# A change to a kernel

A Trainium2 kernel in Tile for eight cores. Each change is traced through the code before it is run; then its result is given, and at the end why.

## The inputs

From the reference program:

~~~python
D_MODEL = 2048
BATCH = 1
SEQ = 256
DEPTH = 2
HEAD_DIM = 128
N_HEADS = D_MODEL // HEAD_DIM
BRANCH_WIDTH = N_HEADS * HEAD_DIM
DSWA_PATTERNS = ((128, 1), (512, 4), (2048, 16))
N_GROUPS = 3
DSWA_QBLOCK = 128
MOBA_BLOCK = 256
MOBA_TOPK = 3
MOBA_QCHUNK = 16
N_MIXERS = 2
N_A = (DEPTH + 1) // 2
N_B = DEPTH // 2
A_IN_WIDTH = (3 * N_GROUPS + 1) * BRANCH_WIDTH
B_IN_WIDTH = 4 * BRANCH_WIDTH
EPS = 1e-6
NEG = -1e30
kernel_name = "hybrid_dilated_moba_adaln_trunk"
_drawn_inputs = setup_float32
def setup_float32(seed: int = 0) -> dict:
    key = jax.random.key(0)
    ks = jax.random.split(key, 10)
    f32 = jnp.float32
    x = jax.random.normal(ks[0], (BATCH, SEQ, D_MODEL), f32)
    c = jax.random.normal(ks[1], (BATCH, D_MODEL), f32)
    norm_w = 1.0 + 0.02 * jax.random.normal(ks[2], (DEPTH, D_MODEL), f32)
    mod_w = jax.random.normal(ks[3], (DEPTH, D_MODEL, 3 * D_MODEL), f32) * (0.5 * D_MODEL ** -0.5)
    mod_b = 0.02 * jax.random.normal(ks[4], (DEPTH, 3 * D_MODEL), f32)
    a_w_in = jax.random.normal(ks[5], (N_A, D_MODEL, A_IN_WIDTH), f32) * D_MODEL ** -0.5
    a_w_out = jax.random.normal(ks[6], (N_A, BRANCH_WIDTH, D_MODEL), f32) * BRANCH_WIDTH ** -0.5
    b_w_in = jax.random.normal(ks[7], (N_B, D_MODEL, B_IN_WIDTH), f32) * D_MODEL ** -0.5
    b_w_out = jax.random.normal(ks[8], (N_B, BRANCH_WIDTH, D_MODEL), f32) * BRANCH_WIDTH ** -0.5
    final_norm_w = 1.0 + 0.02 * jax.random.normal(ks[9], (D_MODEL,), f32)
    return {"x": x, "c": c, "norm_w": norm_w, "mod_w": mod_w, "mod_b": mod_b,
            "a_w_in": a_w_in, "a_w_out": a_w_out, "b_w_in": b_w_in, "b_w_out": b_w_out,
            "final_norm_w": final_norm_w}
def setup_float32(seed=0):
    import zlib
    import numpy as np
    out = dict(_drawn_inputs(seed))
    spreads = {}
    factors = {'norm_w': 8.0, 'mod_b': 4.903, 'final_norm_w': 2.791}
    for name, (base, spread) in spreads.items():
        noise = np.random.default_rng([zlib.crc32(name.encode()), seed]).standard_normal(out[name].shape)
        drawn = base * np.exp(spread * noise) if base else spread * noise
        out[name] = __import__('jax').numpy.asarray(drawn.astype(out[name].dtype))
    for name, factor in factors.items():
        out[name] = (out[name] * factor).astype(out[name].dtype)
    return out
def setup_inputs():
    return {k: jnp.asarray(v).astype(jnp.bfloat16) for k, v in setup_float32(0).items()}
~~~

## The kernel

This version passes the check below.

~~~python
import numpy as np
import concourse.bass as bass
from concourse import mybir
BF = mybir.dt.bfloat16
F32 = mybir.dt.float32
F16 = mybir.dt.float16
FR = mybir.dt.float32r
ET = mybir.EngineType
WINDOW = 5
ALU = mybir.AluOpType
ACTF = mybir.ActivationFunctionType
AX = mybir.AxisListType
P = 128
S = 256
D = 2048
KT = D // P
SCALE = 128 ** -0.5
EPS = 1e-6
ALL = ("core_a", "core_b", "hbm")
def input_shard_spec():
    return {
        "a_w_out": (None, None, ALL),
        "b_w_out": (None, None, ALL),
        "final_norm_w": (ALL,),
    }
def _tables():
    q = np.arange(P)[:, None]
    k = np.arange(P)[None, :]
    big = np.float32(-1e32)
    def tab(dist, ok):
        return np.where(ok, -dist.astype(np.float32), big).astype(np.float32)
    d0 = q - k
    d1 = q + P - k
    cols = []
    for dil in (1, 4, 16):
        cols.append(tab(d0, (d0 >= 0) & (d0 % dil == 0)))
    for dil, win in ((1, 128), (4, 512), (16, 2048)):
        cols.append(tab(d1, (d1 <= win) & (d1 % dil == 0)))
        cols.append(tab(d0, (d0 >= 0) & (d0 % dil == 0)))
    cols.append(tab(d0, d0 >= 0))
    cols.append(tab(d1, d1 >= 0))
    cols.append(tab(d0, d0 >= 0))
    table = np.concatenate(cols, axis=1).astype(np.float32)
    slopes = np.exp2(-8.0 * np.arange(1, 17, dtype=np.float32) / 16).astype(np.float32)
    import ml_dtypes
    return table.astype(ml_dtypes.bfloat16), np.tile(slopes[None, :] / SCALE, (P, 1)).astype(np.float32)
def kernel(tc, ins, outs):
    nc = tc.nc
    out = outs[0]
    G = [list(range(8))]
    x_d, c_d, nw_d, mw_d, mb_d = ins["x"], ins["c"], ins["norm_w"], ins["mod_w"], ins["mod_b"]
    awi, awo, bwi, bwo, fw_d = ins["a_w_in"], ins["a_w_out"], ins["b_w_in"], ins["b_w_out"], ins["final_norm_w"]
    table_np, slopes_np = _tables()
    tab_d = nc.inline_tensor(table_np, "bias_table")
    slp_d = nc.inline_tensor(slopes_np, "slope_table")
    idn_d = nc.inline_tensor(np.eye(P, dtype=np.float32), "ident_table")
    pid = nc.partition_id()
    mine = bass.ds(pid * 256, 256)
    with (
        tc.sbuf_pool(name="cst", bufs=1) as cst,
        tc.sbuf_pool(name="wts", bufs=1) as wts,
        tc.sbuf_pool(name="act", bufs=1) as act,
        tc.sbuf_pool(name="rcv", bufs=1) as rcv,
        tc.sbuf_pool(name="wrk", bufs=2) as wrk,
        tc.psum_pool(name="ps", bufs=1) as ps,
    ):
        def acc(shape, dt=F32, name="acc"):
            return ps.tile(shape, dt, tag="acc", bufs=3, name=name)
        def misc(shape, dt=F32, name="misc"):
            return ps.tile(shape, dt, tag="misc", bufs=2, name=name)
        m1r = [rcv.tile([P, 8, 2, n], F32, name=f"m1r{n}") for n in (4, 12)]
        s1r = rcv.tile([P, 8, 2], F32, name="s1r")
        oa = [rcv.tile([P, 8, S], F16, name=f"oa{h}") for h in range(2)]
        xa = [rcv.tile([P, 8, S + 2], F16, name=f"xa{h}") for h in range(2)]
        ssr = rcv.tile([P, 8, 2], F32, name="ssr")
        bufs = [*m1r, s1r, *oa, *xa, ssr]
        with tc.collective(replica_groups=G, shared_outs=[b[:] for b in bufs], sems=12) as cc, tc.manual_schedule(engines={ET.PE, ET.Pool, ET.SP}):
            sems = list(cc.sems)
            def gather(dst, src, pat="R p f -> S p R f"):
                sem = sems.pop(0)
                inc = cc.remote_dma_broadcast_einops(dst, src, remote_sem=sem, repeat=pat)
                cc.wait_inc(sem, inc, acquire=[dst])
            loads = []
            def ld(dst, src):
                ins = nc.sync.dma_start(out=dst, in_=src)
                if len(loads) >= WINDOW:
                    tc.add_manual_dep(ins.ins, loads[-WINDOW].ins.name, mybir.DependencyInfo(mybir.DependencyClass.Sync, mybir.DependencyReason.DATA), reason="load window")
                loads.append(ins)
            c2 = cst.tile([KT, P], BF, name="c2")
            nc.scalar.dma_start(out=c2[:], in_=c_d[:, :].rearrange("o (t p) -> (o t) p", p=P))
            idf = cst.tile([P, P], F32, name="idf")
            nc.scalar.dma_start(out=idf[:], in_=idn_d[:, :])
            prm = cst.tile([P, P], BF, name="prm")
            xt = [act.tile([P, D], BF, tag="T4", bufs=4, name=f"x{t}") for t in range(2)]
            for t in range(2):
                ld(xt[t][:], x_d[0, t * P:(t + 1) * P, :])
            xnT = [act.tile([P, 8, S], BF, tag="T4", bufs=4, name=f"xnT{i}") for i in range(2)]
            mw0 = mw_d[0].rearrange("(t p) n -> p t n", p=P)[:, bass.ds(pid * 2, 2)]
            mod0 = [wts.tile([P, 2, 2, n], BF, tag=f"M{i}", name=f"mod0{i}") for i, n in enumerate((512, 1536))]
            def load_mod0(i, t, a):
                lo, n = ((0, 512), (512, 1536))[i]
                ld(mod0[i][:, t, a], mw0[:, t, a * D + lo:a * D + lo + n])
            awv = awi[0].rearrange("(kt p) (a n) -> p kt a n", p=P, a=10)
            wqk = {}
            def load_wqk(k):
                if k % 2 == 0:
                    wqk[k // 2] = wts.tile([P, 2, 6, 256], BF, tag="W", bufs=6, name="wqk")
                for qk in range(2):
                    ld(wqk[k // 2][:, k % 2, qk::2], awv[:, k, qk:9:3, mine])
            for t in range(2):
                for a in range(2):
                    load_mod0(0, t, a)
            ld(prm[0:96, :], mb_d[:, :].rearrange("l (t p) -> (l t) p", p=P))
            ld(prm[96:128, :], nw_d[:, :].rearrange("l (t p) -> (l t) p", p=P))
            for k in range(2):
                load_wqk(k)
            for t in range(2):
                for a in range(2):
                    load_mod0(1, t, a)
            for k in range(2, KT):
                load_wqk(k)
            early = tc.manual_schedule(engines={ET.Activation, ET.DVE})
            early.__enter__()
            onf = cst.tile([P, P], F32, name="onf")
            nc.vector.memset(onf[:], 1.0)
            mhalf = cst.tile([P, 2], F32, name="mhalf")
            nc.gpsimd.memset(mhalf[:], -0.5)
            onb = cst.tile([P, 1], BF, name="onb")
            nc.vector.memset(onb[:], 1.0)
            ss = cst.tile([P, 2, 2], F32, name="ss")
            nc.vector.memset(ss[:], 0.0)
            idb = cst.tile([P, P], BF, name="idb")
            nc.vector.tensor_copy(idb[:], idf[:])
            idh = cst.tile([P, P], F16, name="idh")
            nc.vector.tensor_copy(idh[:], idf[:])
            cth = wrk.tile([KT, P], F32, tag="f", bufs=5, name="cth")
            nc.scalar.activation(out=cth[:], in_=c2[:], func=ACTF.Tanh, scale=0.5)
            chf = wrk.tile([KT, P], F32, tag="f", bufs=5, name="chf")
            nc.vector.tensor_scalar(out=chf[:], in0=c2[:], scalar1=0.5, scalar2=None, op0=ALU.mult)
            cs = wrk.tile([KT, P], F32, tag="f", bufs=5, name="cs")
            nc.vector.scalar_tensor_tensor(out=cs[:], in0=cth[:], scalar=1.0, in1=chf[:], op0=ALU.add, op1=ALU.mult)
            cps = misc([P, KT], F32, "cps")
            nc.tensor.transpose(cps[:], cs[:], idf[0:KT, 0:KT])
            cond = cst.tile([P, KT, 2], F16, name="cond")
            nc.vector.tensor_copy(cond[:, :, 0], cps[:])
            nc.vector.tensor_tensor(out=cond[:, :, 1], in0=cps[:], in1=cond[:, :, 0], op=ALU.subtract)
            condo = cst.tile([P, 2, 2], F16, name="condo")
            nc.vector.tensor_copy(condo[:], cond[:, bass.ds(pid * 2, 2)])
            hT = act.tile([P, KT, S], F16, name="hT")
            junk = hT[:].rearrange("p k s -> p (k s)")
            tps = [acc([P, 8, S], BF, f"tp{i}") for i in range(2)]
            nc.scalar.activation(out=junk[:, 0:1024], in_=xt[0][:, 0:1024], func=ACTF.Square, accum_out=ss[:, 0, 0:1])
            for t in range(2):
                for k in range(KT):
                    nc.tensor.transpose(tps[k // 8][:, k % 8, t * P:(t + 1) * P], xt[t][:, k * P:(k + 1) * P], idb[:])
            prt = cst.tile([P, P], F32, name="prt")
            nc.scalar.activation(out=junk[:, 2048:3072], in_=xt[1][:, 0:1024], func=ACTF.Square, accum_out=ss[:, 1, 0:1])
            for t in range(2):
                nc.vector.tensor_tensor_reduce(out=junk[:, 2048 * t + 1024:2048 * t + 2048], in0=xt[t][:, 1024:2048], in1=xt[t][:, 1024:2048], scale=1.0, scalar=0.0, op0=ALU.mult, op1=ALU.add, accum_out=ss[:, t, 1:2])
            g0 = cst.tile([P, KT], F32, name="g0")
            s0c = cst.tile([P, KT], F32, name="s0c")
            def mod0_send(i):
                n = (4, 12)[i]
                mp = misc([P, 2, n, 2], F32, f"mp{i}")
                for a in range(2):
                    for j in range(n):
                        for t in range(2):
                            nc.tensor.matmul(mp[:, a, j], lhsT=mod0[i][:, t, a, j * P:(j + 1) * P], rhs=condo[:, t], start=t == 0, stop=t == 1)
                m1s = cst.tile([P, 2, n], F32, name=f"m1s{i}")
                nc.vector.tensor_reduce(out=m1s[:], in_=mp[:], axis=AX.X, op=ALU.add)
                gather(m1r[i][:].rearrange("p r a n -> p r (a n)"), m1s[:].rearrange("p a n -> p (a n)"))
            def mod0_recv(i):
                lo, n = ((0, 4), (4, 12))[i]
                mv = cst.tile([P, 2, n], F32, name=f"m1v{i}")
                nc.vector.tensor_reduce(out=mv[:], in_=m1r[i][:].rearrange("p r a n -> p a n r"), axis=AX.X, op=ALU.add)
                pv = prt[:, 0:32].rearrange("p (a n) -> p a n", a=2)[:, :, lo:lo + n]
                nc.vector.tensor_tensor(out=mv[:], in0=mv[:], in1=pv, op=ALU.add)
                nc.vector.scalar_tensor_tensor(out=g0[:, lo:lo + n], in0=mv[:, 1], scalar=1.0, in1=prt[:, 96 + lo:96 + lo + n], op0=ALU.add, op1=ALU.mult)
                nc.vector.tensor_copy(s0c[:, lo:lo + n], mv[:, 0])
            def xT_copy(q):
                nc.vector.tensor_copy(xnT[q // 2][:, q % 2 * 4:q % 2 * 4 + 4], tps[q // 2][:, q % 2 * 4:q % 2 * 4 + 4])
            r1 = cst.tile([P, 2], F32, name="r1")
            nc.vector.tensor_reduce(out=r1[:], in_=ss[:], axis=AX.X, op=ALU.add)
            nc.vector.tensor_scalar(out=r1[:], in0=r1[:], scalar1=1.0 / D, scalar2=EPS, op0=ALU.mult, op1=ALU.add)
            nc.gpsimd.tensor_tensor(out=r1[:], in0=r1[:], in1=mhalf[:], op=ALU.pow)
            mod0_send(0)
            xT_copy(0)
            def spread(r, name):
                rb = misc([P, S], F32, f"ps_{name}")
                for t in range(2):
                    nc.tensor.matmul(rb[:, t * P:(t + 1) * P], lhsT=r[:, t:t + 1].to_broadcast([P, P]), rhs=idf[:], start=True, stop=True)
                w = cst.tile([P, S], F32, name=name)
                nc.scalar.copy(out=w[:], in_=rb[:])
                return w
            r1b = spread(r1, "r1b")
            pps = misc([P, P], BF, "pps")
            nc.tensor.transpose(pps[:], prm[:], idb[:])
            nc.scalar.copy(out=prt[:], in_=pps[:])
            for q in range(1, 4):
                xT_copy(q)
            slp = cst.tile([P, 2], F32, name="slp")
            ld(slp[:], slp_d[:, bass.ds(pid * 2, 2)])
            tab = act.tile([P, 1536], BF, tag="T4", bufs=4, name="tab")
            ld(tab[:], tab_d[:, :])
            zw = []
            for i in range(2):
                w = act.tile([P, 8, 256], BF, tag="T4", bufs=4, name=f"zw{i}")
                zw.append(w)
                ld(w[:], awv[:, 8 * i:8 * i + 8, 9, mine])
            wv = []
            for k in range(KT):
                w = wts.tile([P, 3, 256], BF, tag="V", bufs=16, name="wv")
                wv.append(w)
                ld(w[:], awv[:, k, 2:9:3, mine])
            def convert(k):
                res = []
                for j in range(2):
                    w = wts.tile([P, 3, 256], FR, tag="wr", bufs=5, name="wr")
                    s = wqk[k // 2][:, k % 2, 3 * j:3 * j + 3]
                    if j == 0:
                        nc.vector.tensor_copy(w[:], s)
                    else:
                        nc.scalar.copy(out=w[:, 0], in_=s[:, 0])
                        nc.gpsimd.tensor_copy(w[:, 1:3], s[:, 1:3])
                    res.append(w)
                return res
            qkp = [acc([P, 2, 2, S], F32, f"qkp{g}") for g in range(3)]
            bias = [cst.tile([P, 1536], F32, name=f"bias{h}") for h in range(2)]
            wrs = {0: convert(0)}
            mod0_recv(0)
            for k in range(KT):
                h32 = wrk.tile([P, S], F32, tag="f", bufs=5, name="h32")
                nc.vector.scalar_tensor_tensor(out=h32[:], in0=xnT[k // 8][:, k % 8], scalar=g0[:, k:k + 1], in1=r1b[:], op0=ALU.mult, op1=ALU.mult)
                hr = wrk.tile([P, S], FR, tag="hr", bufs=3, name="hr")
                nc.scalar.activation(out=hr[:], in_=h32[:], func=ACTF.Identity, bias=s0c[:, k:k + 1])
                nc.scalar.activation(out=hT[:, k], in_=h32[:], func=ACTF.Identity, bias=s0c[:, k:k + 1])
                if k + 1 < KT and k + 1 not in wrs:
                    wrs[k + 1] = convert(k + 1)
                wr = wrs.pop(k)
                for b in range(6):
                    g, qk = b // 2, b % 2
                    for h in range(2):
                        nc.tensor.matmul(qkp[g][:, qk, h], lhsT=wr[b // 3][:, b % 3, h * P:(h + 1) * P], rhs=hr[:], start=k == 0 and h == 0, stop=k == KT - 1 and h == 1)
                if k == 1:
                    mod0_send(1)
                if k == 3:
                    mod0_recv(1)
                if k in (11, 13):
                    h = (k - 11) // 2
                    nc.scalar.activation(out=bias[h][:], in_=tab[:], func=ACTF.Copy, scale=slp[:, h:h + 1])
            early.__exit__(None, None, None)
            mvec = [mw_d[l].rearrange("(kt p) n -> p kt n", p=P)[:, :, bass.ds(pid * 256 + off, 256)] for l, off in ((0, 4096), (1, 0), (1, 2048), (1, 4096))]
            mr = {}
            def load_mr(i):
                w = wts.tile([P, 12, 256], BF, tag="W", bufs=6, name="mr")
                mr[i] = w
                u = 12 * i
                while u < min(12 * i + 12, 64):
                    n = min(16 - u % 16, 12 * i + 12 - u)
                    ld(w[:, u - 12 * i:u - 12 * i + n], mvec[u // 16][:, u % 16:u % 16 + n])
                    u += n
            for i in range(4):
                load_mr(i)
            xs = act.tile([P, 2, 256], BF, name="xs")
            ld(xs[:], x_d[0].rearrange("(t p) n -> p t n", p=P)[:, :, mine])
            fwb = cst.tile([P, 256], BF, name="fwb")
            ld(fwb[:], fw_d[:].unsqueeze(0).to_broadcast([P, 256]))
            woa = wts.tile([P, KT, 256], BF, tag="M1", name="woa")
            for i in range(2):
                ld(woa[:, 8 * i:8 * i + 8], awo[0].rearrange("(kt p) n -> p kt n", p=P)[:, 8 * i:8 * i + 8])
            bwv = bwi[0].rearrange("(kt p) (a n) -> p kt a n", p=P, a=4)
            wb = {}
            for k in [2 * r + ct for ct in range(2) for r in range(8)]:
                wb[k] = wts.tile([P, 4, 256], BF, tag="V", bufs=16, name="wb")
                ld(wb[k][:], bwv[:, k, :, mine])
            wob = []
            for i in range(2):
                w = wts.tile([P, 8, 256], BF, tag="W", bufs=6, name="wob")
                wob.append(w)
                ld(w[:], bwo[0].rearrange("(kt p) n -> p kt n", p=P)[:, 8 * i:8 * i + 8])
            for i in range(4, 6):
                load_mr(i)
            zp = misc([P, 2, S], F32, "zpA")
            def z_proj(ks):
                for k in ks:
                    for h in range(2):
                        nc.tensor.matmul(zp[:, h], lhsT=zw[k // 8][:, k % 8, h * P:(h + 1) * P], rhs=hT[:, k], start=k == 0 and h == 0, stop=k == KT - 1 and h == 1)
            z_proj(range(KT))
            qkT, qkL = [], []
            for g in range(3):
                w = act.tile([P, 2, 2, S], F16, tag="qkT", bufs=3, name=f"qkT{g}")
                wl = act.tile([P, 2, 2, S], F16, tag="qkL", bufs=3, name=f"qkL{g}")
                for a in range(2):
                    nc.scalar.copy(out=w[:, a], in_=qkp[g][:, a])
                    nc.vector.tensor_tensor(out=wl[:, a], in0=qkp[g][:, a], in1=w[:, a], op=ALU.subtract)
                qkT.append(w)
                qkL.append(wl)
            def softmax(sp, bias_ap, n, name):
                sb = act.tile([P, n], F32, tag="T4", bufs=4, name=f"sb_{name}")
                mx = wrk.tile([P, 1], F32, tag="mx", name=f"mx_{name}")
                nc.vector.tensor_tensor_reduce(out=sb[:], in0=sp, in1=bias_ap, scale=1.0, scalar=-3.0e38, op0=ALU.add, op1=ALU.max, accum_out=mx[:])
                nm = wrk.tile([P, 1], F32, tag="nm", name=f"nm_{name}")
                nc.vector.tensor_scalar(out=nm[:], in0=mx[:], scalar1=-SCALE, scalar2=None, op0=ALU.mult)
                sm = wrk.tile([P, 1], F32, tag="sm", name=f"sm_{name}")
                pe = wrk.tile([P, n], F16, tag=f"pe{n}", name=f"pe_{name}")
                nc.scalar.activation(out=pe[:], in_=sb[:], func=ACTF.Exp, bias=nm[:], scale=SCALE, accum_out=sm[:])
                rs = wrk.tile([P, 1], F32, tag="rs", name=f"rs_{name}")
                nc.vector.reciprocal(rs[:], sm[:])
                nc.vector.tensor_scalar(out=pe[:], in0=pe[:], scalar1=rs[:], scalar2=None, op0=ALU.mult)
                return pe
            def attention_probs(q, k, ng, boff, h, name):
                def scores(dst, g, qs, ks):
                    pairs = [(a, b) for a in range(len(q(g))) for b in range(len(k(g))) if a + b < 2]
                    for i, (a, b) in enumerate(pairs):
                        nc.tensor.matmul(dst, lhsT=q(g)[a][:, qs], rhs=k(g)[b][:, ks], start=i == 0, stop=i == len(pairs) - 1)
                s0 = misc([P, ng * P], F32, f"s0{name}")
                for g in range(ng):
                    scores(s0[:, g * P:(g + 1) * P], g, slice(0, P), slice(0, P))
                p0 = softmax(s0[:], bias[h][:, boff:boff + ng * P], ng * P, f"a{name}")
                s1 = acc([P, ng * S], F32, f"s1{name}")
                for g in range(ng):
                    scores(s1[:, g * S:(g + 1) * S], g, slice(P, S), slice(0, S))
                p1 = softmax(s1[:], bias[h][:, boff + ng * P:boff + 3 * ng * P], ng * S, f"b{name}")
                return p0, p1
            def transpose_probs(p0, p1, ng, name):
                tp = acc([P, ng, 3, P], F16, f"tp{name}")
                for g in range(ng):
                    nc.tensor.transpose(tp[:, g, 0], p0[:, g * P:(g + 1) * P], idh[:])
                    nc.tensor.transpose(tp[:, g, 1], p1[:, g * S:g * S + P], idh[:])
                    nc.tensor.transpose(tp[:, g, 2], p1[:, g * S + P:(g + 1) * S], idh[:])
                w = wrk.tile([P, ng, 3, P], F16, tag=f"pT{ng}", name=f"pT{name}")
                nc.scalar.copy(out=w[:], in_=tp[:])
                return w
            def attention_out(pT, v, ng, name):
                op = misc([P, S], F32, f"op{name}")
                for g in range(ng):
                    nc.tensor.matmul(op[:], lhsT=v(g, 0), rhs=pT[:, g, 0:2].rearrange("p a b -> p (a b)"), start=g == 0, stop=False)
                for g in range(ng):
                    nc.tensor.matmul(op[:, P:S], lhsT=v(g, 1), rhs=pT[:, g, 2], start=False, stop=g == ng - 1)
                return op
            th = act.tile([P, 2, S], F32, tag="qkL", bufs=3, name="thA")
            nc.scalar.activation(out=th[:], in_=zp[:], func=ACTF.Tanh, scale=0.5)
            sz = wrk.tile([P, 2, S], F32, tag="z2", bufs=1, name="szA")
            nc.vector.scalar_tensor_tensor(out=sz[:], in0=th[:], scalar=1.0, in1=zp[:], op0=ALU.add, op1=ALU.mult)
            vps = []
            def v_proj(ks):
                for k in ks:
                    if k == 0:
                        vps.extend(acc([P, 768], F32, f"vp{t}") for t in range(2))
                    for t in range(2):
                        lhs = hT[:, k, t * P:(t + 1) * P]
                        nc.tensor.matmul(vps[t][:, 0:512], lhsT=lhs, rhs=wv[k][:, 0:2], start=k == 0, stop=k == KT - 1)
                        nc.tensor.matmul(vps[t][:, 512:768], lhsT=lhs, rhs=wv[k][:, 2], start=k == 0, stop=k == KT - 1)
            def probs_a(h):
                return attention_probs(lambda g: (qkT[g][:, 0, h], qkL[g][:, 0, h]), lambda g: (qkT[g][:, 1, h], qkL[g][:, 1, h]), 3, 0, h, f"A{h}")
            pa, pTa = [probs_a(0)], []
            v_proj(range(0, 4))
            pa.append(probs_a(1))
            v_proj(range(4, 10))
            pTa.append(transpose_probs(*pa[0], 3, "A0"))
            v_proj(range(10, 13))
            pTa.append(transpose_probs(*pa[1], 3, "A1"))
            v_proj(range(13, 16))
            va = [act.tile([P, 3, 256], F16, name=f"va{t}") for t in range(2)]
            nc.scalar.copy(out=va[0][:], in_=vps[0][:].rearrange("p (g n) -> p g n", g=3))
            nc.vector.tensor_copy(va[1][:], vps[1][:].rearrange("p (g n) -> p g n", g=3))
            for h in range(2):
                op = attention_out(pTa[h], lambda g, t, h=h: va[t][:, g, h * P:(h + 1) * P], 3, f"A{h}")
                go = wrk.tile([P, S], F16, tag="b", bufs=4, name=f"goA{h}")
                nc.vector.scalar_tensor_tensor(out=go[:], in0=op[:], scalar=0.5, in1=sz[:, h], op0=ALU.mult, op1=ALU.mult)
                gather(oa[h][:], go[:])
            own = cst.tile([P, 4, 2], F32, name="own")
            def own_mod(lo, hi):
                mp2 = misc([P, hi - lo, 2, 2], F32, f"mp2{lo}")
                for v in range(lo, hi):
                    for ct in range(2):
                        for k in range(KT):
                            u = 16 * v + k
                            nc.tensor.matmul(mp2[:, v - lo, ct], lhsT=mr[u // 12][:, u % 12, ct * P:(ct + 1) * P], rhs=cond[:, k], start=k == 0, stop=k == KT - 1)
                nc.vector.tensor_reduce(out=own[:, lo:hi], in_=mp2[:], axis=AX.X, op=ALU.add)
                for v in range(lo, hi):
                    nc.vector.tensor_tensor(out=own[:, v], in0=own[:, v], in1=prt[:, bass.ds(pid * 2 + 32 + 16 * v, 2)], op=ALU.add)
            own_mod(0, 3)
            gather(s1r[:], own[:, 1])
            g1 = cst.tile([P, 2], F32, name="g1")
            nc.vector.scalar_tensor_tensor(out=g1[:], in0=own[:, 2], scalar=1.0, in1=prt[:, bass.ds(pid * 2 + 112, 2)], op0=ALU.add, op1=ALU.mult)
            xsp = misc([P, 2, S], BF, "xsp")
            for ct in range(2):
                for t in range(2):
                    nc.tensor.transpose(xsp[:, ct, t * P:(t + 1) * P], xs[:, t, ct * P:(ct + 1) * P], idb[:])
            xsT = act.tile([P, 2, S], BF, name="xsT")
            nc.vector.tensor_copy(xsT[:], xsp[:])
            x1T, sq = [], []
            for ct in range(2):
                yp = misc([P, S], F32, f"ypA{ct}")
                for h in range(2):
                    for r in range(8):
                        nc.tensor.matmul(yp[:], lhsT=woa[:, 2 * r + h, ct * P:(ct + 1) * P], rhs=oa[h][:, r], start=h == 0 and r == 0, stop=h == 1 and r == 7)
                w = act.tile([P, S], F32, name=f"x1T{ct}")
                nc.vector.scalar_tensor_tensor(out=w[:], in0=yp[:], scalar=own[:, 0, ct:ct + 1], in1=xsT[:, ct], op0=ALU.mult, op1=ALU.add)
                x1T.append(w)
                xg = wrk.tile([P, S], F16, tag="b", bufs=4, name=f"xg{ct}")
                nc.vector.scalar_tensor_tensor(out=xg[:], in0=w[:], scalar=g1[:, ct:ct + 1], in1=r1b[:], op0=ALU.mult, op1=ALU.mult)
                gather(xa[ct][:, :, 0:S], xg[:])
                w2 = wrk.tile([P, S], BF, tag="b", bufs=4, name=f"sq{ct}")
                nc.scalar.activation(out=w2[:], in_=w[:], func=ACTF.Square)
                sq.append(w2)
            ssp = misc([P, 2], F32, "ssp")
            for t in range(2):
                for ct in range(2):
                    nc.tensor.matmul(ssp[:, t:t + 1], lhsT=sq[ct][:, t * P:(t + 1) * P], rhs=onb[:], start=ct == 0, stop=ct == 1)
            sss = cst.tile([P, 2], F32, name="sss")
            nc.vector.tensor_copy(sss[:], ssp[:])
            gather(ssr[:], sss[:])
            s1b = cst.tile([P, KT], F16, name="s1b")
            nc.vector.tensor_copy(s1b[:], s1r[:].rearrange("p r c -> p (r c)"))
            bp = misc([P, 3, 2], F32, "bp")
            for ai, a in enumerate((0, 2, 3)):
                for h in range(2):
                    for k in range(KT):
                        nc.tensor.matmul(bp[:, ai, h:h + 1], lhsT=wb[k][:, a, h * P:(h + 1) * P], rhs=s1b[:, k:k + 1], start=k == 0, stop=k == KT - 1)
            bsh = cst.tile([P, 3, 2], F32, name="bsh")
            nc.vector.tensor_copy(bsh[:], bp[:])
            bzh = cst.tile([P, 2], F32, name="bzh")
            nc.vector.tensor_scalar(out=bzh[:], in0=bsh[:, 2], scalar1=0.5, scalar2=None, op0=ALU.mult)
            qkb = acc([P, 2, 2, S], F32, "qkb")
            for ct in range(2):
                for r in range(8):
                    for qk in range(2):
                        for h in range(2):
                            nc.tensor.matmul(qkb[:, qk, h], lhsT=wb[2 * r + ct][:, qk, h * P:(h + 1) * P], rhs=xa[ct][:, r, 0:S], start=ct == 0 and r == 0 and h == 0, stop=ct == 1 and r == 7 and h == 1)
            r2 = cst.tile([P, 2], F32, name="r2")
            nc.vector.tensor_reduce(out=r2[:], in_=ssr[:].rearrange("p r j -> p j r"), axis=AX.X, op=ALU.add)
            nc.vector.tensor_scalar(out=r2[:], in0=r2[:], scalar1=1.0 / D, scalar2=EPS, op0=ALU.mult, op1=ALU.add)
            nc.gpsimd.tensor_tensor(out=r2[:], in0=r2[:], in1=mhalf[:, 0:2], op=ALU.pow)
            ir1 = cst.tile([P, 2], F32, name="ir1")
            nc.vector.reciprocal(ir1[:], r1[:])
            nc.vector.tensor_tensor(out=r2[:], in0=r2[:], in1=ir1[:], op=ALU.mult)
            r2b = spread(r2, "r2b")
            qkT1 = act.tile([P, 2, 2, S], F16, tag="qkL", bufs=3, name="qkT1")
            for h in range(2):
                w = wrk.tile([P, S], F32, tag="f", bufs=5, name=f"qr{h}")
                nc.vector.tensor_tensor(out=w[:], in0=qkb[:, 0, h], in1=r2b[:], op=ALU.mult)
                nc.scalar.activation(out=qkT1[:, 0, h], in_=w[:], func=ACTF.Identity, bias=bsh[:, 0, h:h + 1])
                nc.vector.tensor_tensor(out=qkT1[:, 1, h], in0=qkb[:, 1, h], in1=r2b[:], op=ALU.mult)
            vb = []
            def vb_proj(t):
                vp = acc([P, 256], F32, f"vbp{t}")
                for ct in range(2):
                    for r in range(8):
                        nc.tensor.matmul(vp[:], lhsT=xa[ct][:, r, t * P:(t + 1) * P], rhs=wb[2 * r + ct][:, 2], start=ct == 0 and r == 0, stop=ct == 1 and r == 7)
                w = act.tile([P, 256], F16, tag="qkL", bufs=3, name=f"vb{t}")
                nc.scalar.activation(out=w[:], in_=vp[:], func=ACTF.Copy, scale=r2[:, t:t + 1])
                vb.append(w)
            def zb_proj(h):
                zq = acc([P, S], F32, f"zpB{h}")
                for ct in range(2):
                    for r in range(8):
                        nc.tensor.matmul(zq[:], lhsT=wb[2 * r + ct][:, 3, h * P:(h + 1) * P], rhs=xa[ct][:, r, 0:S], start=ct == 0 and r == 0, stop=ct == 1 and r == 7)
                zr = wrk.tile([P, S], F32, tag="f", bufs=5, name=f"zrB{h}")
                nc.vector.tensor_tensor(out=zr[:], in0=zq[:], in1=r2b[:], op=ALU.mult)
                t1 = wrk.tile([P, S], F32, tag="f", bufs=5, name=f"thB{h}")
                nc.scalar.activation(out=t1[:], in_=zr[:], func=ACTF.Tanh, scale=0.5, bias=bzh[:, h:h + 1])
                zz = wrk.tile([P, S], F32, tag="f", bufs=5, name=f"zzB{h}")
                nc.vector.tensor_scalar(out=zz[:], in0=zr[:], scalar1=bsh[:, 2, h:h + 1], scalar2=0.5, op0=ALU.add, op1=ALU.mult)
                w = act.tile([P, S], F32, name=f"szB{h}")
                nc.vector.scalar_tensor_tensor(out=w[:], in0=t1[:], scalar=1.0, in1=zz[:], op0=ALU.add, op1=ALU.mult)
                return w
            def finish_head(h):
                pT = transpose_probs(*pb[h], 1, f"B{h}")
                op = attention_out(pT, lambda g, t, h=h: vb[t][:, h * P:(h + 1) * P], 1, f"B{h}")
                go = wrk.tile([P, S], F16, tag="b", bufs=4, name=f"goB{h}")
                nc.vector.scalar_tensor_tensor(out=go[:], in0=op[:], scalar=bsh[:, 1, h:h + 1], in1=szb[h][:], op0=ALU.add, op1=ALU.mult)
                gather(oa[h][:], go[:])
            vb_proj(0)
            pb = [attention_probs(lambda g, h=h: (qkT1[:, 0, h],), lambda g, h=h: (qkT1[:, 1, h],), 1, 1152, h, f"B{h}") for h in range(2)]
            vb_proj(1)
            szb = [zb_proj(0)]
            finish_head(0)
            szb.append(zb_proj(1))
            finish_head(1)
            own_mod(3, 4)
            x1p = misc([P, 2, 256], F32, "x1p")
            for t in range(2):
                for ct in range(2):
                    nc.tensor.transpose(x1p[:, t, ct * P:(ct + 1) * P], x1T[ct][:, t * P:(t + 1) * P], idf[:])
            x1k = act.tile([P, 2, 256], F32, tag="qkT", bufs=3, name="x1k")
            nc.scalar.copy(out=x1k[:], in_=x1p[:])
            gp = misc([P, 256], F32, "gp")
            for ct in range(2):
                dg = wrk.tile([P, P], F32, tag="dg", name=f"dgg{ct}")
                nc.vector.tensor_scalar(out=dg[:], in0=idf[:], scalar1=own[:, 3, ct:ct + 1], scalar2=None, op0=ALU.mult)
                nc.tensor.matmul(gp[:, ct * P:(ct + 1) * P], lhsT=onf[:], rhs=dg[:], start=True, stop=True)
            gb = act.tile([P, 256], F32, name="gb")
            nc.scalar.copy(out=gb[:], in_=gp[:])
            yt = [misc([P, 256], F32, f"ypB{t}") for t in range(2)]
            for h in range(2):
                for t in range(2):
                    for r in range(8):
                        nc.tensor.matmul(yt[t][:], lhsT=oa[h][:, r, t * P:(t + 1) * P], rhs=wob[r // 4][:, 2 * (r % 4) + h], start=h == 0 and r == 0, stop=h == 1 and r == 7)
            fr = [xa[t][:].bitcast(BF) for t in range(2)]
            for t in range(2):
                w = wrk.tile([P, 256], F32, tag="f", bufs=5, name=f"yg{t}")
                nc.vector.tensor_tensor(out=w[:], in0=yt[t][:], in1=gb[:], op=ALU.mult)
                x2 = wrk.tile([P, 256], F32, tag="f", bufs=5, name=f"x2{t}")
                nc.vector.tensor_tensor(out=x2[:], in0=w[:], in1=x1k[:, t], op=ALU.add)
                junk = wrk.tile([P, 256], BF, tag="b", bufs=4, name=f"jk{t}")
                xw = act.tile([P, 258], BF, name=f"xw{t}")
                nc.scalar.activation(out=junk[:], in_=x2[:], func=ACTF.Square, accum_out=xw[:, 256:258].bitcast(F32))
                nc.vector.tensor_tensor(out=xw[:, 0:256], in0=x2[:], in1=fwb[:], op=ALU.mult)
                gather(fr[t].bitcast(mybir.dt.uint16), xw[:].bitcast(mybir.dt.uint16))
            for t in range(2):
                r3 = wrk.tile([P, 1], F32, tag="r3", name=f"r3{t}")
                nc.vector.tensor_reduce(out=r3[:], in_=fr[t][:, :, 256:258].bitcast(F32).rearrange("p r j -> p (r j)"), axis=AX.X, op=ALU.add)
                nc.vector.tensor_scalar(out=r3[:], in0=r3[:], scalar1=1.0 / D, scalar2=EPS, op0=ALU.mult, op1=ALU.add)
                nc.gpsimd.tensor_tensor(out=r3[:], in0=r3[:], in1=mhalf[:, 0:1], op=ALU.pow)
                fo = act.tile([P, 8, 256], BF, tag="T4", bufs=4, name=f"fo{t}")
                nc.vector.tensor_scalar(out=fo[:], in0=fr[t][:, :, 0:256], scalar1=r3[:], scalar2=None, op0=ALU.mult)
                nc.sync.dma_start(out=out[0, t * P:(t + 1) * P, :], in_=fo[:].rearrange("p r n -> p (r n)"))
~~~

## The check

Each version is built for the chip and then run in the instruction-level simulator with its race detector on. The run must end, and the outputs must be finite and agree with the reference within bounds. A version can fail by a data race, a semaphore race, a deadlock, NaN or inf, wrong values, a read of memory that it has not written, or a refusal by the build. The simulator fills memory that was never written with NaN and refuses most reads of bytes that still belong to an earlier tile. Tile gives a tile its slot at its first write; tiles of one tag take their slots in the order in which the code first writes them, while other ready work may be reordered; a deadlock over slots is found when the kernel is built. The race detector takes semaphore waits and drains, with what follows from them, as order. Queue order serves between TensorE's matmuls and transposes, except in the row-tile case below; on another engine it does not order a compute instruction's write after an earlier compute instruction's read, whatever the distance. It also counts as data races, when nothing orders them, two engines on one PSUM bank and 32-partition quadrant, reads included; two matmuls from different row tiles of one tiling mode into one bank and quadrant; and two Pool instructions in which different Q7 cores both read or both write the same 16 partitions, the cores being counted from each operand's start partition. A wait on an engine's compute instruction covers its earlier compute instructions. Most reads of SBUF or PSUM bytes last written under another tensor's name are refused, padding included.

## Change 1, to the kernel above

~~~diff
--- before.py
+++ after.py
@@ -6,7 +6,7 @@
 F16 = mybir.dt.float16
 FR = mybir.dt.float32r
 ET = mybir.EngineType
-WINDOW = 5
+IN_FLIGHT = 1050 * 1024
 ALU = mybir.AluOpType
 ACTF = mybir.ActivationFunctionType
 AX = mybir.AxisListType
@@ -68,57 +68,59 @@
             return ps.tile(shape, dt, tag="acc", bufs=3, name=name)
         def misc(shape, dt=F32, name="misc"):
             return ps.tile(shape, dt, tag="misc", bufs=2, name=name)
-        m1r = [rcv.tile([P, 8, 2, n], F32, name=f"m1r{n}") for n in (4, 12)]
+        m1r = [rcv.tile([P, 8, 2, n], F32, name=f"m1r{n}") for n in (4, 4, 8)]
         s1r = rcv.tile([P, 8, 2], F32, name="s1r")
         oa = [rcv.tile([P, 8, S], F16, name=f"oa{h}") for h in range(2)]
         xa = [rcv.tile([P, 8, S + 2], F16, name=f"xa{h}") for h in range(2)]
         ssr = rcv.tile([P, 8, 2], F32, name="ssr")
         bufs = [*m1r, s1r, *oa, *xa, ssr]
-        with tc.collective(replica_groups=G, shared_outs=[b[:] for b in bufs], sems=12) as cc, tc.manual_schedule(engines={ET.PE, ET.Pool, ET.SP}):
+        with tc.collective(replica_groups=G, shared_outs=[b[:] for b in bufs], sems=13) as cc, tc.manual_schedule(engines={ET.PE, ET.Pool, ET.SP}):
             sems = list(cc.sems)
             def gather(dst, src, pat="R p f -> S p R f"):
                 sem = sems.pop(0)
                 inc = cc.remote_dma_broadcast_einops(dst, src, remote_sem=sem, repeat=pat)
                 cc.wait_inc(sem, inc, acquire=[dst])
             loads = []
-            def ld(dst, src):
+            def order(ins, on, why):
+                tc.add_manual_dep(ins.ins, on.ins.name, mybir.DependencyInfo(mybir.DependencyClass.Sync, mybir.DependencyReason.DATA), reason=why)
+            def ld(dst, src, after=None):
                 ins = nc.sync.dma_start(out=dst, in_=src)
-                if len(loads) >= WINDOW:
-                    tc.add_manual_dep(ins.ins, loads[-WINDOW].ins.name, mybir.DependencyInfo(mybir.DependencyClass.Sync, mybir.DependencyReason.DATA), reason="load window")
-                loads.append(ins)
+                loads.append((ins, 2 * int(np.prod(dst.shape))))
+                total = 0
+                for prev, size in reversed(loads):
+                    total += size
+                    if total > IN_FLIGHT and prev is not ins:
+                        order(ins, prev, "load window")
+                        break
+                if after is not None:
+                    order(ins, after, "send first")
+            idf = cst.tile([P, P], F32, name="idf")
+            nc.scalar.dma_start(out=idf[:], in_=idn_d[:, :])
             c2 = cst.tile([KT, P], BF, name="c2")
             nc.scalar.dma_start(out=c2[:], in_=c_d[:, :].rearrange("o (t p) -> (o t) p", p=P))
-            idf = cst.tile([P, P], F32, name="idf")
-            nc.scalar.dma_start(out=idf[:], in_=idn_d[:, :])
             prm = cst.tile([P, P], BF, name="prm")
             xt = [act.tile([P, D], BF, tag="T4", bufs=4, name=f"x{t}") for t in range(2)]
             for t in range(2):
-                ld(xt[t][:], x_d[0, t * P:(t + 1) * P, :])
+                for a in range(2):
+                    ld(xt[t][:, a * 1024:a * 1024 + 1024], x_d[0, t * P:(t + 1) * P, a * 1024:a * 1024 + 1024])
             xnT = [act.tile([P, 8, S], BF, tag="T4", bufs=4, name=f"xnT{i}") for i in range(2)]
             mw0 = mw_d[0].rearrange("(t p) n -> p t n", p=P)[:, bass.ds(pid * 2, 2)]
-            mod0 = [wts.tile([P, 2, 2, n], BF, tag=f"M{i}", name=f"mod0{i}") for i, n in enumerate((512, 1536))]
-            def load_mod0(i, t, a):
-                lo, n = ((0, 512), (512, 1536))[i]
-                ld(mod0[i][:, t, a], mw0[:, t, a * D + lo:a * D + lo + n])
+            COLS = ((0, 512), (512, 512), (1024, 1024))
+            mod0 = [wts.tile([P, 2, 2, n], BF, tag=f"M{i}", name=f"mod0{i}") for i, (lo, n) in enumerate(COLS)]
+            def load_mod0(i, after=None):
+                lo, n = COLS[i]
+                for t in range(2):
+                    for a in range(2):
+                        ld(mod0[i][:, t, a], mw0[:, t, a * D + lo:a * D + lo + n], after)
             awv = awi[0].rearrange("(kt p) (a n) -> p kt a n", p=P, a=10)
             wqk = {}
-            def load_wqk(k):
+            def load_wqk(k, after=None):
                 if k % 2 == 0:
                     wqk[k // 2] = wts.tile([P, 2, 6, 256], BF, tag="W", bufs=6, name="wqk")
                 for qk in range(2):
-                    ld(wqk[k // 2][:, k % 2, qk::2], awv[:, k, qk:9:3, mine])
-            for t in range(2):
-                for a in range(2):
-                    load_mod0(0, t, a)
-            ld(prm[0:96, :], mb_d[:, :].rearrange("l (t p) -> (l t) p", p=P))
-            ld(prm[96:128, :], nw_d[:, :].rearrange("l (t p) -> (l t) p", p=P))
-            for k in range(2):
-                load_wqk(k)
-            for t in range(2):
-                for a in range(2):
-                    load_mod0(1, t, a)
-            for k in range(2, KT):
-                load_wqk(k)
+                    ld(wqk[k // 2][:, k % 2, qk::2], awv[:, k, qk:9:3, mine], after if qk == 0 else None)
+            load_mod0(0)
+            load_wqk(0)
             early = tc.manual_schedule(engines={ET.Activation, ET.DVE})
             early.__enter__()
             onf = cst.tile([P, P], F32, name="onf")
@@ -133,6 +135,13 @@
             nc.vector.tensor_copy(idb[:], idf[:])
             idh = cst.tile([P, P], F16, name="idh")
             nc.vector.tensor_copy(idh[:], idf[:])
+            warm = cst.tile([P, 512], BF, name="warm")
+            nc.vector.memset(warm[:], 0.0)
+            def keep_warm(n):
+                wp = misc([P, 512], F32, "warm")
+                for i in range(n):
+                    nc.tensor.matmul(wp[:], lhsT=warm[:, 0:P], rhs=warm[:], start=True, stop=True)
+            keep_warm(6)
             cth = wrk.tile([KT, P], F32, tag="f", bufs=5, name="cth")
             nc.scalar.activation(out=cth[:], in_=c2[:], func=ACTF.Tanh, scale=0.5)
             chf = wrk.tile([KT, P], F32, tag="f", bufs=5, name="chf")
@@ -159,18 +168,20 @@
                 nc.vector.tensor_tensor_reduce(out=junk[:, 2048 * t + 1024:2048 * t + 2048], in0=xt[t][:, 1024:2048], in1=xt[t][:, 1024:2048], scale=1.0, scalar=0.0, op0=ALU.mult, op1=ALU.add, accum_out=ss[:, t, 1:2])
             g0 = cst.tile([P, KT], F32, name="g0")
             s0c = cst.tile([P, KT], F32, name="s0c")
+            sent = []
             def mod0_send(i):
-                n = (4, 12)[i]
+                n = (4, 4, 8)[i]
                 mp = misc([P, 2, n, 2], F32, f"mp{i}")
                 for a in range(2):
                     for j in range(n):
                         for t in range(2):
                             nc.tensor.matmul(mp[:, a, j], lhsT=mod0[i][:, t, a, j * P:(j + 1) * P], rhs=condo[:, t], start=t == 0, stop=t == 1)
                 m1s = cst.tile([P, 2, n], F32, name=f"m1s{i}")
-                nc.vector.tensor_reduce(out=m1s[:], in_=mp[:], axis=AX.X, op=ALU.add)
+                red = nc.vector.tensor_reduce(out=m1s[:], in_=mp[:], axis=AX.X, op=ALU.add)
+                sent.append(red)
                 gather(m1r[i][:].rearrange("p r a n -> p r (a n)"), m1s[:].rearrange("p a n -> p (a n)"))
             def mod0_recv(i):
-                lo, n = ((0, 4), (4, 12))[i]
+                lo, n = ((0, 4), (4, 4), (8, 8))[i]
                 mv = cst.tile([P, 2, n], F32, name=f"m1v{i}")
                 nc.vector.tensor_reduce(out=mv[:], in_=m1r[i][:].rearrange("p r a n -> p a n r"), axis=AX.X, op=ALU.add)
                 pv = prt[:, 0:32].rearrange("p (a n) -> p a n", a=2)[:, :, lo:lo + n]
@@ -184,6 +195,16 @@
             nc.vector.tensor_scalar(out=r1[:], in0=r1[:], scalar1=1.0 / D, scalar2=EPS, op0=ALU.mult, op1=ALU.add)
             nc.gpsimd.tensor_tensor(out=r1[:], in0=r1[:], in1=mhalf[:], op=ALU.pow)
             mod0_send(0)
+            load_wqk(1, sent[0])
+            load_wqk(2)
+            load_mod0(1)
+            ld(prm[0:96, :], mb_d[:, :].rearrange("l (t p) -> (l t) p", p=P))
+            ld(prm[96:128, :], nw_d[:, :].rearrange("l (t p) -> (l t) p", p=P))
+            for k in range(3, 6):
+                load_wqk(k)
+            load_mod0(2)
+            for k in range(6, KT):
+                load_wqk(k)
             xT_copy(0)
             def spread(r, name):
                 rb = misc([P, S], F32, f"ps_{name}")
@@ -206,7 +227,8 @@
             for i in range(2):
                 w = act.tile([P, 8, 256], BF, tag="T4", bufs=4, name=f"zw{i}")
                 zw.append(w)
-                ld(w[:], awv[:, 8 * i:8 * i + 8, 9, mine])
+                for j in range(2):
+                    ld(w[:, 4 * j:4 * j + 4], awv[:, 8 * i + 4 * j:8 * i + 4 * j + 4, 9, mine])
             wv = []
             for k in range(KT):
                 w = wts.tile([P, 3, 256], BF, tag="V", bufs=16, name="wv")
@@ -245,6 +267,10 @@
                     mod0_send(1)
                 if k == 3:
                     mod0_recv(1)
+                if k == 5:
+                    mod0_send(2)
+                if k == 7:
+                    mod0_recv(2)
                 if k in (11, 13):
                     h = (k - 11) // 2
                     nc.scalar.activation(out=bias[h][:], in_=tab[:], func=ACTF.Copy, scale=slp[:, h:h + 1])
@@ -256,7 +282,7 @@
                 mr[i] = w
                 u = 12 * i
                 while u < min(12 * i + 12, 64):
-                    n = min(16 - u % 16, 12 * i + 12 - u)
+                    n = min(16 - u % 16, 12 * i + 12 - u, 4)
                     ld(w[:, u - 12 * i:u - 12 * i + n], mvec[u // 16][:, u % 16:u % 16 + n])
                     u += n
             for i in range(4):
@@ -265,9 +291,9 @@
             ld(xs[:], x_d[0].rearrange("(t p) n -> p t n", p=P)[:, :, mine])
             fwb = cst.tile([P, 256], BF, name="fwb")
             ld(fwb[:], fw_d[:].unsqueeze(0).to_broadcast([P, 256]))
-            woa = wts.tile([P, KT, 256], BF, tag="M1", name="woa")
-            for i in range(2):
-                ld(woa[:, 8 * i:8 * i + 8], awo[0].rearrange("(kt p) n -> p kt n", p=P)[:, 8 * i:8 * i + 8])
+            woa = wts.tile([P, KT, 256], BF, tag="M2", name="woa")
+            for i in range(4):
+                ld(woa[:, 4 * i:4 * i + 4], awo[0].rearrange("(kt p) n -> p kt n", p=P)[:, 4 * i:4 * i + 4])
             bwv = bwi[0].rearrange("(kt p) (a n) -> p kt a n", p=P, a=4)
             wb = {}
             for k in [2 * r + ct for ct in range(2) for r in range(8)]:
@@ -277,7 +303,8 @@
             for i in range(2):
                 w = wts.tile([P, 8, 256], BF, tag="W", bufs=6, name="wob")
                 wob.append(w)
-                ld(w[:], bwo[0].rearrange("(kt p) n -> p kt n", p=P)[:, 8 * i:8 * i + 8])
+                for j in range(2):
+                    ld(w[:, 4 * j:4 * j + 4], bwo[0].rearrange("(kt p) n -> p kt n", p=P)[:, 8 * i + 4 * j:8 * i + 4 * j + 4])
             for i in range(4, 6):
                 load_mr(i)
             zp = misc([P, 2, S], F32, "zpA")
~~~

### Trace

1. Hunks in order.
   - `WINDOW` becomes `IN_FLIGHT`, a byte budget of 1075200.
   - `m1r` goes from widths (4, 12) to (4, 4, 8), in pool `rcv` (`bufs=1`, no `tag=`).
   - `sems` goes from 12 to 13.
   - `ld` gets the byte window and an `after` edge; `order` is new.
   - `idf` and `c2` swap on the Activation queue, and the `xt` loads are halved.
   - `mod0` becomes three tiles, tags M0, M1, M2, and the load order is rearranged.
   - `warm` (1024 B per partition) and `keep_warm(6)` are added, taking one `misc` bank.
   - `mod0_send` and `mod0_recv` get index 2; `sent` records the reduces.
   - The `wqk`, `mod0[1..2]` and `prm` loads move behind `mod0_send(0)`.
   - `zw`, `mr`, `woa` and `wob` loads are cut finer; `woa` moves to tag M2.

2. Semaphores. `sems.pop(0)` runs once per gather: three for `m1r`, two `oa` in layer A, one `s1r`, two `xa`, one `ssr`, two `oa` in layer B, two `fr`. The sum is 13, matching `sems=13`.

3. Byte window. The four `xt` pieces are 262144 B each, 1048576 together, under 1075200. The next load, a `mod0[0]` piece of 131072 B, walks back: 131072, 393216, 655360, 917504, 1179648, so it depends on the first `xt` piece. Every edge points to an earlier load on the same SP queue. `prev is not ins` keeps a load from naming itself. `slp` is counted at half its bytes, which only loosens the window. No cycle arises here.

4. Edge `load_wqk(1, sent[0])`. SP stops until the DVE reduce of `mp0` ends. What does that reduce need? It needs `mod0[0]`, `condo`, and the DVE and PE work ahead of it: `xt`, `c2`, `idf`. All those loads are issued before it. `prm` is first needed by the `pps` transpose, which stands after the reduce. The edge closes without a cycle.

5. Loads against uses.
   - `prm` is loaded before `nc.tensor.transpose(pps[:], prm[:], idb[:])`.
   - `mod0[1]` is loaded before the k == 1 send, and `mod0[2]` before the k == 5 send.
   - `g0` columns 0 to 3 come from recv(0), 4 to 7 from recv(1) at the end of trip 3, and 8 to 15 from recv(2) at the end of trip 7.
   - Trips 4 and 8 are the first readers of the later parts, so every column is written in time.

6. W slots. There are eight `wqk` tiles on six slots. k = 12 needs convert(0) and convert(1); convert(1) stands in trip 0 after `mod0_recv(0)`, which needs `prm`, already loaded. `mod0[2]` is issued before k = 6, ahead of any slot wait. No cycle here.

7. PSUM. `misc` tiles in order: warm, cps, mp0, ps_r1b, pps, mp1, mp2, zpA, alternating over two banks. `warm` is [128, 512] fp32, exactly 2048 B. Its six matmuls stay on TensorE, which the check accepts in queue order. Each other tile is read by DVE or ACT before its bank comes round again. `acc` holds six banks and `misc` two, eight in all.

8. M tags. M1 was 2·2·1536·2 = 12288 B. Now M1 is 4096 B and M2 is 8192 B, and `woa` is 16·256·2 = 8192 B. The sum is unchanged. `woa` waits for send(2)'s matmuls, which do not depend on it. The `mr` pieces: u = 0, 4, 8, then 12, 16, 20; all are multiples of four and cover 64.

9. Space, padded to 32 B, counting all three `m1r` as separate: `cst` 19328, `wts` 101376, `act` 48192, `rcv` 17600, `wrk` 25920, total 212416 B. The SBUF page of the Trainium skill gives about 208 KiB usable. It fits with about 400 B left, a narrow margin.

10. Names in `rcv`. The line is `[rcv.tile([P, 8, 2, n], F32, name=f"m1r{n}") for n in (4, 4, 8)]`. The names come out as m1r4, m1r4, m1r8. Which tag do untagged tiles take? The passing code answers: `w = act.tile([P, S], F32, name=f"x1T{ct}")` is run twice under the one variable `w`, in a pool with `bufs=1`, and both tiles live until `x1p`. `szB{h}` does the same. The tag must therefore follow the given name. The old widths 4 and 12 gave two names; the new ones give the same name twice.

11. Consequence. `m1r[0]` and `m1r[1]` share tag m1r4 with one slot. Both are named together in `shared_outs=[b[:] for b in bufs]`, as destinations that peers write by remote DMA, so both must have addresses while the collective is open. `m1r[0]` can be released only after its last access: the gather and `mod0_recv(0)`, both inside the block. If slots are taken at the opening, `m1r[1]` waits for a release that lies behind the opening itself, a cycle the build finds. The code of `tc.collective` is not printed, so the instant of allocation is not shown.

12. If the slot were instead taken at gather(1), would sharing be sound? gather(1) stands in trip 1, after recv(0) on this core. But a peer's second send follows only that peer's own recv(0). Nothing printed orders it after this core's read of `m1r[0]`, so the peer could write over bytes still being read. That path is a data race, so it gives no pass either.

    With the one slot shared, step 9's total drops by 256 B, to 212160.

13. Weighing. Semaphores, loads, PSUM and W slots close; space closes narrowly. The duplicated name m1r4 in a one-slot pool does not close. The forecast is a slot deadlock found at build: the second m1r4 waits for the first, which the open collective still holds. A race between a peer's send(1) and recv(0) ranks second, and a plain refusal by the builder third.

Verdict before the run: it deadlocks (chance of passing: 10 in 100).

### Result

The version deadlocked.

~~~text
concourse.bass_interp.DeadlockException: Deadlock detected!
Tile m1r4_120 (needed by I-129, InstRemoteDMABroadcastHostgenTriggerAnt from kernel.py::77) is waiting for a slot of tag 'm1r4' (without tag= or offset=, a tile's tag is its name) of pool 'rcv' (bufs=1); all of that tag's slots are held by m1r4_119.
Tile wqk_296 (needed by I-297, InstDMACopy from kernel.py::87) is waiting for a slot of tag 'W' of pool 'wts' (bufs=6); all of that tag's slots are held by wqk_153, wqk_261, wqk_272, wqk_281, wqk_286, wqk_291.
If the tiles on a line above must be live at the same time, raise bufs= for their tag or give some of them another tag.
Core 0, ins I-257, InstRemoteDMABroadcastHostgenTriggerAnt from kernel.py::81 deadlocked waiting for instruction I-129, InstRemoteDMABroadcastHostgenTriggerAnt from kernel.py::77 to complete in instruction I-257
Core 0, ins I-258, InstRemoteWaitInc from kernel.py::82 deadlocked waiting for instruction I-257, InstRemoteDMABroadcastHostgenTriggerAnt from kernel.py::81 to complete in instruction I-258
Core 0, ins I-258, InstRemoteWaitInc from kernel.py::82 deadlocked waiting for instruction I-129, InstRemoteDMABroadcastHostgenTriggerAnt from kernel.py::77 to complete in instruction I-258
Core 0, ins I-298, InstDMACopy from kernel.py::87 deadlocked waiting for instruction I-297, InstDMACopy from kernel.py::87 to start in instruction I-298
Core 0, ins I-299, InstDMACopy from kernel.py::87 deadlocked waiting for instruction I-298, InstDMACopy from kernel.py::87 to start in instruction I-299
Core 0, ins I-303, InstDMACopy from kernels/tile_own_9bc40f5
~~~

## Trying a fix

Steps 10 and 11 found it: m1r4_120, needed by I-129, waits in pool 'rcv' (bufs=1) for the slot of m1r4_119. The widths (4, 4, 8) repeat a name, so each receive tile needs its own. The 'W' line for wqk_296 is taken as a consequence, as step 6 closes.

~~~diff
--- before.py
+++ after.py
@@ -69,5 +69,5 @@
         def misc(shape, dt=F32, name="misc"):
             return ps.tile(shape, dt, tag="misc", bufs=2, name=name)
-        m1r = [rcv.tile([P, 8, 2, n], F32, name=f"m1r{n}") for n in (4, 4, 8)]
+        m1r = [rcv.tile([P, 8, 2, n], F32, name=f"m1r{i}") for i, n in enumerate((4, 4, 8))]
         s1r = rcv.tile([P, 8, 2], F32, name="s1r")
         oa = [rcv.tile([P, 8, S], F16, name=f"oa{h}") for h in range(2)]
~~~

The names m1r0, m1r1 and m1r2 give three tags with one slot each, so all three destinations can live through the collective and no peer's send lands on another part. Space returns to 212416 B, about 400 B under the limit. The thirteen gathers match sems=13. The W slots free after convert(1) and convert(3), whose inputs are loaded earlier. A second fault hidden by the deadlock is the remaining risk. Chance of passing: 88 in 100.

The patched version passed the check.

The run confirms that distinct names close the deadlock, and that nothing else in change 1 fails the check; the 'W' line went with it. It does not test the patched version on a chip. The patch cures the fault for the check. It adds no order and gives up no part of the change. The 212416 B total was built, but the run prints no space figure that would confirm the margin.

## Why change 1 failed

The deciding rule is in the message: without `tag=` or `offset=`, a tile's tag is its name. Every tile in `shared_outs=[b[:] for b in bufs]` needs its slot when the collective opens, and the accesses that could end the first tile's life come only after that. Before the change, widths 4 and 12 gave two names, so the same naming scheme was harmless.

On a chip. The build stops while the instructions are being ordered, so no program exists and nothing reaches a chip.

The trace in hindsight. Steps 10 and 11 decided the outcome: one name, one slot, and both tiles needed at the opening.

Step 11 rested on the unprinted `tc.collective` ("the instant of allocation is not shown"). I-129 settles this: the opening itself needs the second tile. Step 12's race after a later slot grant therefore never arises; the patched version gives the tiles separate slots and does not have it.

Step 10 is false in "`szB{h}` does the same". `finish_head(0)` reads szB0 before `zb_proj(1)` writes szB1, so those two need not live together. The `x1T{ct}` pair alone carries the argument.

Step 1 is too wide in "The `wqk`, `mod0[1..2]` and `prm` loads move behind `mod0_send(0)`": `load_wqk(0)` stays ahead of it. Nothing in the outcome turns on this.

Recounted and right: 13 semaphores, 1075200 B, the 1179648 walk, 212416 B. The patched version has that total, and its build fits it.

To carry over. When a change alters the list from which tile names are formed, check that the names stay distinct. In an SBUF pool with `bufs=1`, without `tag=`, `offset=` or a `bufs=` on the tile, two equal names share one slot, and a collective whose `shared_outs` lists both cannot open.
